# A change to a kernel

A Trainium2 kernel in Tile. Each change is traced through the code before it is run; then its result is given, and at the end why.

## The inputs

From the reference program:

~~~python
D_MODEL = 1024
BATCH = 1
SEQ = 512
DEPTH = 2
GRID_W = 64
CTX_LEN = 256
N_BRANCH = 4
MIX_W = D_MODEL // N_BRANCH
HEAD_DIM = 64
N_HEADS = MIX_W // HEAD_DIM
MLSTM_CHUNK = 128
DECAY_LORA = 32
ICLR_LORA = 32
GATE_LORA = 64
RWKV_GN_EPS = 64e-5
Q_LORA = 192
KV_LORA = 128
QK_NOPE = 64
QK_ROPE = 32
V_HEAD = HEAD_DIM
ROPE_BASE = 10000.0
Q_BLOCK = 128
LRU_C = 8.0
CONV_W = 4
LRU_BLOCKS = N_HEADS
LRU_BS = MIX_W // LRU_BLOCKS
D_FF = 4 * D_MODEL
ALPHA = (2 * DEPTH) ** 0.25
BETA = (8 * DEPTH) ** -0.25
LN_EPS = 1e-5
RMS_EPS = 1e-6
MLSTM_COLS = 4 * MIX_W + 4 * N_HEADS
RWKV_COLS = 3 * MIX_W + 2 * DECAY_LORA + 2 * ICLR_LORA + GATE_LORA
MLA_COLS = Q_LORA + KV_LORA + QK_ROPE
LRU_COLS = MIX_W
IN_WIDTHS = (N_BRANCH * D_MODEL, MLSTM_COLS, RWKV_COLS, MLA_COLS, LRU_COLS)
D_IN = N_BRANCH * D_MODEL + MLSTM_COLS + RWKV_COLS + MLA_COLS + LRU_COLS
kernel_name = 'hybrid_flow_trunk_mlstm_rwkv7_mla_rglru'
~~~

The reference program's inputs, by name, type and shape:

~~~text
x: float32 [1, 512, 1024]
c: float32 [1, 1024]
ctx: float32 [1, 256, 1024]
c_ctx: float32 [1024]
w_mod: float32 [2, 1024, 6144]
b_mod: float32 [2, 6144]
w_in: float32 [2, 1024, 6704]
mlstm_gate_b: float32 [2, 2, 2, 4]
mlstm_norm_g: float32 [2, 256]
rwkv_mu: float32 [2, 960]
rwkv_w0: float32 [2, 2, 256]
rwkv_w2: float32 [2, 2, 32, 256]
rwkv_a0: float32 [2, 2, 256]
rwkv_a2: float32 [2, 2, 32, 256]
rwkv_g2: float32 [2, 64, 256]
rwkv_kk: float32 [2, 256]
rwkv_ka: float32 [2, 256]
rwkv_rk: float32 [2, 4, 64]
rwkv_gn_g: float32 [2, 256]
mla_qn_g: float32 [2, 192]
mla_kvn_g: float32 [2, 128]
mla_wuq: float32 [2, 192, 384]
mla_wuk: float32 [2, 128, 256]
mla_wuv: float32 [2, 128, 256]
lru_conv_w: float32 [2, 4, 256]
lru_conv_b: float32 [2, 256]
lru_wa: float32 [2, 2, 4, 64, 64]
lru_ba: float32 [2, 2, 256]
lru_wx: float32 [2, 2, 4, 64, 64]
lru_bx: float32 [2, 2, 256]
lru_lambda: float32 [2, 2, 256]
w_branch: float32 [2, 4, 256, 1024]
w_out: float32 [2, 1024, 1024]
ln1_g: float32 [2, 1024]
ln1_b: float32 [2, 1024]
w_ff1: float32 [2, 1024, 4096]
w_ff2: float32 [2, 4096, 1024]
ln2_g: float32 [2, 1024]
ln2_b: float32 [2, 1024]
~~~

## The kernel

This version passes the check below. Parts that the changes do not touch are left out, as marked.

~~~python
from contextlib import ExitStack
import numpy as np
import concourse.bass as bass
import concourse.bacc as bacc
import concourse.tile as tile
from concourse import mybir
from concourse.bass_utils import run_bass_kernel_spmd
F32 = mybir.dt.float32
F32R = mybir.dt.float32r
BF16 = mybir.dt.bfloat16
AF = mybir.ActivationFunctionType
ALU = mybir.AluOpType
AX = mybir.AxisListType
PSUM = bass.MemoryType.PSUM
DRAM = bass.MemoryType.DRAM
D = 1024
NCTX = 256
NLAT = 512
T = NCTX + NLAT
DEPTH = 2
MIX = 256
ALPHA = (2 * DEPTH) ** 0.25
EXPMH = float(np.exp(-0.5))
VEC = {}
# ... lines 25 to 29 left out
]:
    VEC[_name] = (_n, _w)
    _n += _w
NVEC = _n
SMC = {}
# ... lines 35 to 38 left out
NSM = _n
CST = {}
_n = 0
for _name, _w in [
    ("ident", 128), ("bones", 128), ("ones", 128), ("msc", 256), ("lev", 160), ("id32", 32),
    ("rope", 769), ("rst64", 64 * 2 + 1), ("selmod", 2),
]:
    CST[_name] = (_n, _w)
    _n += _w
NCST = _n
IP = dict(r0=32, k0=33, v0=34, r1=35, k1=36, v1=37, wdad=38, cqgd=39, lru0=40, lru1=41, cq0=42, ckv=43, mix2=44,
          mq0=45, mk0=46, mv0=47, mo0=48, mq1=49, mk1=50, mv1=51, mo1=52)
NIP = 53
# ... lines 52 to 78 left out
def _swap(idx):
    return idx[8:16] + idx[0:8] + idx[24:32] + idx[16:24]
def _constants():
# ... lines 82 to 90 left out
    m1 = np.where(isrho, s >= t, s > t)
# ... lines 92 to 94 left out
    for l in range(5):
        b = 1 << l
        m = ((tt // b) ^ (ss // b)) == 1
        lev.append(np.where(m, -1.0 if l == 0 else 1.0, 0.0))
    put("lev", np.concatenate(lev, 1).astype(np.float32))
    put("id32", (tt == ss).astype(np.float32))
    rope = np.zeros((128, 769), np.float32)
    rope[0:64] = (np.arange(769) % 128 != 0).astype(np.float32)[None]
    q = 8
    inv = (1.0 / (np.float32(10000.0) ** (np.arange(q, dtype=np.float32) / np.float32(q)))).astype(np.float32)
    row = np.repeat(np.arange(NLAT // 64, dtype=np.float32), 64)
    col = np.tile(np.arange(64, dtype=np.float32), NLAT // 64)
    ar = (row[:, None] * inv).astype(np.float32)
    ac = (col[:, None] * inv).astype(np.float32)
    rope[64:96, 0:NLAT] = np.concatenate([np.cos(ar), np.cos(ar), np.cos(ac), np.cos(ac)], 1).T
    rope[96:128, 0:NLAT] = np.concatenate([-np.sin(ar), np.sin(ar), -np.sin(ac), np.sin(ac)], 1).T
    put("rope", rope)
    put("rst64", np.broadcast_to((np.arange(129) % 64 != 0).astype(np.float32)[None], (128, 129)))
    sel = np.zeros((4, 2), np.float32)
    sel[0, 0] = sel[2, 0] = 1.0
    sel[1, 1] = sel[3, 1] = 1.0
    put("selmod", sel)
    return c
def _kblocks(w):
    k, n = w.shape
    return w.reshape(k // 128, 128, n // 128, 128).transpose(2, 1, 0, 3)
def _layout(inp):
# ... lines 122 to 125 left out
    a["cc"] = np.stack([g["c"][0], g["c_ctx"]], 1).reshape(8, 128, 2).transpose(1, 0, 2)
    a["wmod"] = g["w_mod"].reshape(DEPTH, 2, 4, 128, 24, 256).transpose(0, 4, 1, 3, 2, 5)
    cols = _inproj_columns()
    win = np.zeros((DEPTH, NIP, 128, 8, 128), np.float32)
    for i in range(NIP):
        ix = np.array(cols[i])
# ... lines 132 to 140 left out
    def pv(name, arr):
        n = arr.shape[1] // 128
        vec[:, :, VEC[name][0]:VEC[name][0] + n] = arr.reshape(DEPTH, n, 128).transpose(0, 2, 1)
# ... lines 144 to 198 left out
    a["mml"] = np.concatenate([np.where(i[:, None] <= i[None, :], 0.0, -1e30),
                               np.where(i[:, None] >= i[None, :], 0.0, -1e30)], 1).astype(np.float32)
    return {k: np.ascontiguousarray(v) for k, v in a.items()}
GC = 2
A, B = slice(0, 64), slice(64, 128)
CTX, LAT = (0, NCTX), (NCTX, T)
NF, NK = 15, 19
RATE = (0.3, 2.0)
class Trunk:
    def __init__(self, tc, ins, out, dbg=None, depth=DEPTH, stop=None):
        self.tc, self.nc, self.ins, self.out = tc, tc.nc, ins, out
        self.dbg = dbg or {}
        self.depth = depth
        self.stop = stop
    def dump(self, name, ap):
        if name in self.dbg:
            self.nc.sync.dma_start(self.dbg[name], ap)
    def c(self, name, rows=slice(0, 128), a=0, b=None):
        o, w = CST[name]
        return self.cst[rows, o + a:o + (w if b is None else b)]
    def v(self, name, i=0, rows=slice(0, 128)):
        o = VEC[name][0] + i
        return self.vec[rows, o:o + 1]
    def dv(self, name, i=0, rows=slice(0, 128)):
        o = self.dvo[name] + i
        return self.dvec[rows, o:o + 1]
    def bias(self, val):
        i = self.bidx[val]
        return self.cbias[:, i:i + 1]
    def f(self, nm, shape=(128, T), dt=F32):
        return self.sp.tile(list(shape), dt, tag="f", name=nm, bufs=NF)
    def k(self, nm, shape=(128, T), dt=F32):
        return self.sp.tile(list(shape), dt, tag="k", name=nm, bufs=NK)
    def sbt(self, nm, shape, tag=None, bufs=1, dt=F32):
        return self.sp.tile(list(shape), dt, tag=tag or nm, name=nm, bufs=bufs)
    def fp(self, nm):
        return self.pp.tile([128, 512], F32, tag="fp", name=nm, bufs=2)
    def kp(self, nm):
        return self.pp.tile([128, 512], F32, tag="kp", name=nm, bufs=2)
    def split(self, hi, lo, src):
        self.nc.scalar.activation(hi, src, AF.Copy)
        self.nc.vector.tensor_tensor(lo, src, hi.bitcast(F32), op=ALU.subtract)
    def run(self):
        nc, tc = self.nc, self.tc
        with ExitStack() as ctx:
            pool = lambda name, **k: ctx.enter_context(tc.tile_pool(name=name, bufs=1, **k))
            self.cp = pool("const")
            self.wp = pool("weights")
            self.hp = pool("acts")
            self.sp = pool("slots")
            self.dram = pool("dram", space=DRAM)
            self.l = 0
            self.modulation()
            self.mods = [self.cp.tile([128, 48, 2], F32, name=f"mod{l}") for l in range(self.depth)]
            self.vecs = [self.cp.tile([128, NVEC], F32, name=f"vec{l}") for l in range(self.depth)]
            self.cst = self.cp.tile([128, NCST], F32, name="cst")
            self.cbias = self.cp.tile([128, 6], F32, name="cbias")
            self.bidx = {}
            for i, val in enumerate((1e-12, 1.0, 1e-5, 1e-6, 64e-5, 1e-5 / (ALPHA * ALPHA))):
                nc.vector.memset(self.cbias[:, i:i + 1], val)
                self.bidx[val] = i
            self.xd = self.dram.tile([128, 8, T], F32, name="xd")
            self.od = self.dram.tile([4, 128, 2, T], F32, name="od")
            self.rkv = self.dram.tile([128, 3, T], F32, name="rkv")
            self.su = self.dram.tile([2, 36, T], F32, name="su")
            for l in range(self.depth):
                self.layer(l)
                if self.stop is not None and self.stop[0] == l:
                    return
    def load_w(self, src, key=None):
        nc = self.nc
        if key is not None and key in self.wcache:
            return self.wcache[key]
        raw = self.wp.tile([128, 1024], F32, tag="wraw", bufs=2, name="wraw")
        nc.sync.dma_start(raw, src)
        hi = self.wp.tile([128, 1024], F32R, tag="whi", bufs=2, name="whi")
        lo = self.wp.tile([128, 1024], F32R, tag="wlo", bufs=2, name="wlo")
        self.split(hi, lo, raw)
        w = (hi.rearrange("p (k m) -> p k m", m=128), lo.rearrange("p (k m) -> p k m", m=128))
        self.wcache = dict(list(self.wcache.items())[-1:])
        self.wcache[key if key is not None else object()] = w
        return w
    wcache = {}
    def ps_full(self):
        return self.pp.tile([128, 1024], F32, tag="m2", name="m2", bufs=2 if self.full else 1), 256
    def ps_one(self, a0, wide=False):
        tags = (["m2"] if self.full else ["m1", "m1"]) + (["fp"] if wide else [])
        tags += ["m2"] if wide and not self.full else []
        tag = tags[self.rr % len(tags)]
        self.rr += 1
        n = {"m2": 2 if self.full else 1, "m1": 2, "fp": 2}[tag]
        t = self.pp.tile([128, 1024 if tag == "m2" else 512], F32, tag=tag, name=tag, bufs=n)
        return t[:, 0:512], -a0
    rr = 0
    def ps_for(self, rngs, wide=False):
        return self.ps_full() if len(rngs) == 2 else self.ps_one(rngs[0][0], wide)
    def ranges(self, full):
        return [CTX, LAT] if full else [LAT]
    pe = 0.0
    def mm(self, out, lhsT, rhs, start, stop):
        n = int(np.prod(out.shape[1:]))
        w = max(0.107, n * 0.00042) if rhs.dtype in (F32R, BF16) else max(0.107, n * 0.00168)
        self.pe += w * (1.0 if lhsT.shape[0] > 64 else 0.7)
        self.nc.tensor.matmul(out, lhsT=lhsT, rhs=rhs, start=start, stop=stop)
    def mm32(self, out, lhsT, rhs, row, col):
        self.pe += 0.035
        self.nc.tensor.matmul(out, lhsT=lhsT, rhs=rhs, start=True, stop=True, tile_position=(32 * row, 32 * col))
    def tr(self, out, src, ident):
        self.pe += 0.22
        self.nc.tensor.transpose(out, src, ident)
    def tick(self, latency=1.0):
        return latency
    def mm3(self, ps, off, w, ks, act, aks, rngs):
        nc = self.nc
        (whi, wlo), (ahi, alo) = w, act
        n = len(ks)
        for i, (k, ak) in enumerate(zip(ks, aks)):
            for j, (ww, aa) in enumerate(((whi, ahi), (whi, alo), (wlo, ahi))):
                for a, b in rngs:
                    self.mm(ps[:, a + off:b + off], lhsT=ww[:, k, :], rhs=aa[ak][:, a:b],
                                     start=(i == 0 and j == 0), stop=(i == n - 1 and j == 2))
    def mmf(self, ps, lhsT, rhs_fn, rngs, off, start=True, stop=True):
        for a, b in rngs:
            self.mm(ps[:, a + off:b + off], lhsT=lhsT, rhs=rhs_fn(a, b), start=start, stop=stop)
    def inproj(self, name, full):
        i = IP[name] if isinstance(name, str) else name
        w = self.load_w(self.ins["win"][self.l, i])
        ps, off = self.ps_for(self.ranges(full))
        self.mm3(ps, off, w, range(8), self.h, range(8), self.ranges(full))
        return ps, off
    def modulation(self):
        nc = self.nc
        ccs = self.cp.tile([128, 8, 2], F32, name="ccs")
        nc.sync.dma_start(ccs, self.ins["cc"])
        th = self.cp.tile([128, 8, 2], F32, name="ccth")
        nc.scalar.activation(th, ccs, AF.Tanh, scale=0.5)
        nc.vector.tensor_scalar(th, th, 0.5, 0.5, op0=ALU.mult, op1=ALU.add)
        nc.vector.tensor_tensor(ccs, th, ccs, op=ALU.mult)
        sr = self.cp.tile([128, 8, 128], F32R, name="ccsr")
        z = self.cp.tile([128, 128], F32, name="zeros")
        nc.gpsimd.memset(z, 0.0)
        nc.vector.tensor_copy(sr, z.unsqueeze(1).to_broadcast([128, 8, 128]))
        nc.vector.tensor_copy(sr[:, :, 0:2], ccs)
        nc.vector.tensor_tensor(sr[:, :, 2:4], ccs, sr[:, :, 0:2].bitcast(F32), op=ALU.subtract)
        self.sr = sr
    def mod_block(self, l, blk):
        nc = self.nc
        ps = self.fp("pmod")
        for half in range(2):
            hi, lo = self.load_w(self.ins["wmod"][l, blk, half])
            hi, lo = (z.rearrange("p (k a) m -> p k (a m)", a=2) for z in (hi, lo))
            for k in range(4):
                for j, w in enumerate((hi, lo)):
                    self.mm(ps[:, 0:256], lhsT=self.sr[:, 4 * half + k, :], rhs=w[:, k, :],
                                     start=(half == 0 and k == 0 and j == 0), stop=(half == 1 and k == 3 and j == 1))
        row = self.cp.tile([128, 256], F32, tag="modrow", name="modrow", bufs=2)
        nc.scalar.activation(row, ps[:, 0:256], AF.Copy)
        pq = self.fp("pq")
        for half in range(2):
            self.mm(pq[:, 2 * half:2 * half + 2], lhsT=row[:, 128 * half:128 * half + 128],
                    rhs=self.c("selmod"), start=True, stop=True)
        j = 2 * blk
        o = VEC["b_mod"][0] + j
        nc.vector.tensor_tensor(self.mods[l][:, j:j + 2, :], pq[:, 0:4].rearrange("p (a b) -> p a b", b=2),
                                self.vecs[l][:, o:o + 2].unsqueeze(2).to_broadcast([128, 2, 2]), op=ALU.add)
    def layer(self, l):
        nc, tc = self.nc, self.tc
        self.l = l
        full = self.full = l < DEPTH - 1
        with ExitStack() as ctx:
            self.pp = ctx.enter_context(tc.tile_pool(name=f"psum{l}", bufs=1, space=PSUM, reuse_waits="tile"))
            self.vec = self.vecs[l]
            self.mod = self.mods[l]
            if l == 0:
                nc.sync.dma_start(self.vecs[0], self.ins["vec"][0])
                nc.sync.dma_start(self.cst, self.ins["cst"])
                for blk in range(8):
                    self.mod_block(0, blk)
                for j in range(1, self.depth):
                    nc.sync.dma_start(self.vecs[j], self.ins["vec"][j])
            self.derived()
            if l == 0:
                self.first_h()
            self.todo = [(m, b) for m in range(l, self.depth) for b in range(24) if (m, b) not in self.moddone]
            self.moddone |= set(self.todo)
            self.mixers()
            if self.stop == (l, "mix"):
                return
            self.merge_last()
            self.post(l)
    moddone = {(0, b) for b in range(8)}
    def more_mod(self, n):
        for _ in range(min(n, len(self.todo))):
            self.mod_block(*self.todo.pop(0))
    def derived(self):
        nc = self.nc
        self.dvo = {}
        n = 0
        for nm, w in [("hmu", 8), ("omu", 8), ("w0h", 4), ("a0h", 4), ("kaA", 2), ("kaB", 2), ("bah", 4), ("bxh", 4),
                      ("sl", 4), ("slh", 4), ("mngh", 2), ("tmp", 12), ("hs1", 16), ("hb1", 16), ("hs2", 16), ("hb2", 16),
                      ("gm1", 16), ("gm2", 16)]:
            self.dvo[nm] = n
            n += w
        self.dvec = self.cp.tile([128, n], F32, tag="dvec", name="dvec", bufs=2)
        V = lambda nm: self.vec[:, VEC[nm][0]:VEC[nm][0] + VEC[nm][1]]
        Dv = lambda nm, w: self.dvec[:, self.dvo[nm]:self.dvo[nm] + w]
        self.Dv2 = lambda nm: Dv(nm, 16).rearrange("p (a b) -> p a b", b=2)
        ts = lambda o, i, a, b: nc.vector.tensor_scalar(o, i, a, b, op0=ALU.mult, op1=ALU.add)
        ts(Dv("hmu", 8), V("mu"), 0.5, 0.0)
        ts(Dv("omu", 8), V("mu"), -1.0, 1.0)
        ts(Dv("w0h", 4), V("w0"), 0.5, 0.0)
        ts(Dv("a0h", 4), V("a0"), 0.5, 0.0)
        ts(Dv("kaA", 2), V("ka"), -0.5, 1.0)
        ts(Dv("kaB", 2), V("ka"), 0.5, 0.0)
        ts(Dv("bah", 4), V("ba"), 0.5, 0.0)
        ts(Dv("bxh", 4), V("bx"), 0.5, 0.0)
        ts(Dv("mngh", 2), V("mng"), 0.5, 0.0)
        t = Dv("tmp", 12)
        nc.vector.scalar_tensor_tensor(t[:, 0:4], V("lam"), -1.0, V("lam"), op0=ALU.mult, op1=ALU.min)
        nc.scalar.activation(t[:, 4:8], t[:, 0:4], AF.Exp)
        nc.scalar.activation(t[:, 8:12], t[:, 4:8], AF.Ln, bias=self.bias(1.0))
        nc.vector.tensor_scalar(t[:, 0:4], V("lam"), -1.0, 0.0, op0=ALU.mult, op1=ALU.max)
        nc.vector.tensor_tensor(t[:, 0:4], t[:, 0:4], t[:, 8:12], op=ALU.add)
        ts(Dv("sl", 4), t[:, 0:4], 8.0, 0.0)
        ts(Dv("slh", 4), t[:, 0:4], 4.0, 0.0)
    def norm_scales(self, which):
        nc = self.nc
        if which == 1:
            m, sh, sc, gt = self.mod, 24, 32, 16
        else:
            m, sh, sc, gt = (self.mods[self.l + 1] if self.l + 1 < self.depth else None), 0, 8, 40
        gm = self.Dv2(f"gm{which}")
        nc.vector.tensor_scalar(gm, self.mod[:, gt:gt + 8, :], 1.0 / ALPHA, 0.0, op0=ALU.mult, op1=ALU.add)
        if m is None:
            return
        V = lambda nm: self.vec[:, VEC[nm][0]:VEC[nm][0] + 8].unsqueeze(2).to_broadcast([128, 8, 2])
        g, b = self.Dv2(f"hs{which}"), self.Dv2(f"hb{which}")
        nc.vector.tensor_scalar(g, m[:, sc:sc + 8, :], 1.0, 1.0, op0=ALU.mult, op1=ALU.add)
        nc.vector.tensor_tensor(b, g, V(f"ln{which}_b"), op=ALU.mult)
        nc.vector.tensor_tensor(b, b, m[:, sh:sh + 8, :], op=ALU.add)
        nc.vector.tensor_tensor(g, g, V(f"ln{which}_g"), op=ALU.mult)
    def new_h(self):
        t = lambda nm: [self.hp.tile([128, T], F32R, tag="h", name=nm, bufs=16) for _ in range(8)]
        self.h = (t("hhi"), t("hlo"))
    def first_h(self):
        nc = self.nc
        sc = self.Dv2("hs2")
        nc.vector.tensor_scalar(sc, self.mod[:, 8:16, :], 1.0, 1.0, op0=ALU.mult, op1=ALU.add)
        self.new_h()
        for k in range(8):
            xt = self.f("xt")
            nc.sync.dma_start(xt, self.ins["xT"][:, k, :])
            h32 = self.f("h32")
            for (a, b), j in ((LAT, 0), (CTX, 1)):
                nc.vector.tensor_scalar(h32[:, a:b], xt[:, a:b], sc[:, k, j:j + 1], self.mod[:, k, j:j + 1],
                                        op0=ALU.mult, op1=ALU.add)
            self.split(self.h[0][k], self.h[1][k], h32)
    def mixers(self):
        nc = self.nc
        self.cqgd = self.k("cqgd")
        if self.l == 0:
            self.mml = self.cp.tile([128, 2, 128], F32, name="mml")
            nc.sync.dma_start(self.mml, self.ins["mml"].rearrange("p (d k) -> p d k", d=2))
        self.smr = self.k("smr")
        nc.sync.dma_start(self.smr, self.ins["sm"][self.l, :, 0:768])
        threads = [[self.rwkv(), 0.0, RATE[0]], [self.foreground(), 0.0, RATE[1]]]
        filler = self.filler()
        now = 0.0
        self.pe = 0.0
        while threads or filler:
            ready = [t for t in threads if t[1] <= now]
            if ready:
                t = ready[0]
                try:
                    latency = next(t[0])
                    now += self.pe
                    t[1] = now + latency * t[2]
                except StopIteration:
                    threads.remove(t)
            elif filler:
                try:
                    next(filler)
                    now += self.pe
                except StopIteration:
                    filler = None
            else:
                now = min(t[1] for t in threads)
            self.pe = 0.0
    def foreground(self):
        yield from self.lru()
        yield from self.mla()
        yield from self.mlstm()
        self.z = [None] * 8
        for n in (3, 2, 0):
            yield from self.gates(n, n == 3)
    def filler(self):
        yield from self.second_pair()
        while self.todo:
            self.more_mod(1)
            yield
    def store_o(self, n, t, o):
        self.nc.sync.dma_start(self.od[n, :, t, :] if self.full else self.od[n, :, t, 256:768],
                               o if self.full else o[:, 256:768])
        self.dump(f"o{n}{t}_{self.l}", o)
    def gates(self, n, first):
        nc = self.nc
        full = self.full
        q0 = 0 if full else 256
        R = self.ranges(full)
        ohi, olo = [None] * 2, [None] * 2
        for t in range(2):
            ot = self.f("ot")
            nc.sync.dma_start(ot[:, q0:T], self.od[n, :, t, q0:T])
            ohi[t], olo[t] = self.f("ohi", dt=F32R), self.f("olo", dt=F32R)
            self.split(ohi[t][:, q0:T], olo[t][:, q0:T], ot[:, q0:T])
        for dt in range(8):
            raw = self.wp.tile([128, 256], F32, tag="wbraw", bufs=2, name="wbraw")
            nc.sync.dma_start(raw, self.ins["wbr"][self.l, n, dt])
            hi = self.wp.tile([128, 256], F32R, tag="wbhi", bufs=2, name="wbhi")
            lo = self.wp.tile([128, 256], F32R, tag="wblo", bufs=2, name="wblo")
            self.split(hi, lo, raw)
            wb = tuple(z.rearrange("p (k m) -> p k m", m=128) for z in (hi, lo))
            ps, off = self.inproj(8 * n + dt, full)
            th = self.f("gth")
            nc.scalar.activation(th[:, q0:T], ps[:, q0 + off:T + off], AF.Tanh, scale=0.5)
            ps, off = self.ps_for(R)
            self.mm3(ps, off, wb, range(2), (ohi, olo), range(2), R)
            if first:
                self.z[dt] = self.f("z")
            dst = self.z[dt] if first else th
            nc.vector.scalar_tensor_tensor(dst[:, q0:T], th[:, q0:T], 1.0, ps[:, q0 + off:T + off], op0=ALU.add, op1=ALU.mult)
            if not first:
                nc.gpsimd.tensor_tensor(self.z[dt][:, q0:T], self.z[dt][:, q0:T], th[:, q0:T], op=ALU.add)
            yield self.tick()
    def merge_last(self):
        nc = self.nc
        q0 = 0 if self.full else 256
        self.zs = ([], [])
        for dt, _ in enumerate(self.gates(1, False)):
            al = self.k if dt < 5 else self.f
            hi, lo = al("zhi", dt=F32R), al("zlo", dt=F32R)
            z = self.z[dt]
            nc.scalar.activation(hi[:, q0:T], z[:, q0:T], AF.Copy, scale=0.5)
            nc.vector.scalar_tensor_tensor(lo[:, q0:T], z[:, q0:T], 0.5, hi[:, q0:T].bitcast(F32),
                                           op0=ALU.mult, op1=ALU.subtract)
            self.zs[0].append(hi)
            self.zs[1].append(lo)
        self.z = None
    def post(self, l):
        nc = self.nc
        full = self.full
        q0 = 0 if full else 256
        allr = self.ranges(full)
        groups = [(LAT, 0), (CTX, 1)] if full else [((256, 512), 0), ((512, 768), 0)]
        nredo = 3 if full else 5
        while self.todo:
            self.more_mod(1)
        self.norm_scales(1)
        self.norm_scales(2)
        x = []
        for et in range(8):
            x.append(self.f("x"))
            nc.sync.dma_start(x[et][:, q0:T], self.ins["xT"][:, et, q0:T] if l == 0 else self.xd[:, et, q0:T])
        def proj(srcs, act, which, last):
            gm = self.Dv2(f"gm{which}")
            if last:
                self.new_h_next = None
            gens = []
            for gi, (rng, col) in enumerate(groups if last else [(None, None)]):
                ets = list(range(8))
                if gi == 1:
# ... lines 570 to 590 left out
        for _ in gens[0]:
            pass
        def ff1(q, i, fa, rr):
            w = self.load_w(self.ins["wf1"][l, 8 * q + i], ("1", q, i))
            ps, off = self.ps_for(rr, True)
            self.mm3(ps, off, w, range(8), self.h, range(8), rr)
            a, b = rr[0][0], rr[-1][1]
            rl = self.k("rl")
            nc.scalar.activation(rl[:, a:b], ps[:, a + off:b + off], AF.Relu)
            nc.gpsimd.tensor_tensor(rl[:, a:b], rl[:, a:b], rl[:, a:b], op=ALU.mult)
            self.split(fa[0][i][:, a:b], fa[1][i][:, a:b], rl[:, a:b])
# ... lines 602 to 622 left out
    def stats(self, rng):
        return [self.k("s1"), self.k("s2"), rng]
    def add_stat(self, s, x, n):
        a, b = s[2]
        e = n % 2
        eng = (self.nc.gpsimd, self.nc.vector)[e]
        if n < 2:
            s.append(x)
        elif n < 4:
            eng.tensor_tensor(s[e][:, a:b], s[3 + e][:, a:b], x[:, a:b], op=ALU.add)
        else:
            eng.tensor_tensor(s[e][:, a:b], s[e][:, a:b], x[:, a:b], op=ALU.add)
    def layer_norm(self, x, s, rng, col, which):
# ... lines 636 to 639 left out
        R = slice(a, b)
        nxt = which == 1 or l + 1 < self.depth
        ps = self.fp("pmu")[:, 0:n]
# ... lines 643 to 654 left out
        ps = self.fp("pvar")[:, 0:n]
# ... lines 656 to 680 left out
    def lru(self):
        nc = self.nc
        f3 = self.f
        W = [(0, 256), (256, 768)]
        for t in range(2):
            ps, off = self.inproj(f"lru{t}", True)
            up = f3("lrup", (128, 773))
            nc.gpsimd.memset(up[:, 0:2], 0.0)
            nc.gpsimd.memset(up[:, 258:260], 0.0)
            nc.gpsimd.memset(up[:, 772:773], 0.0)
            lw = f3("lruw")
            nc.sync.dma_start(lw[:, 0:512], self.ins["lruw"][self.l, :, 512 * t:512 * t + 512])
            nc.scalar.activation(up[:, 2:258], ps[:, 256:512], AF.Copy)
            nc.scalar.activation(up[:, 260:772], ps[:, 512:1024], AF.Copy)
            yield self.tick()
            xc = f3("xc")
            for (a, b), o in (((0, 256), 0), ((256, 768), 2)):
                nc.vector.tensor_scalar(xc[:, a:b], up[:, a + o:b + o], self.v("conv_w", t), self.v("conv_b", t),
                                        op0=ALU.mult, op1=ALU.add)
                for j in range(1, 4):
                    nc.vector.scalar_tensor_tensor(xc[:, a:b], up[:, a + o + j:b + o + j], self.v("conv_w", 2 * j + t),
                                                   xc[:, a:b], op0=ALU.mult, op1=ALU.add)
            hs = []
            for d in range(2):
                g = []
                for gi in range(2):
                    c0 = (d * 2 + gi) * 128
                    ps, off = self.ps_full()
                    self.mmf(ps, lw[:, c0:c0 + 128], lambda a, b: xc[:, a:b], W, off)
                    th = f3("lth")
                    nc.scalar.activation(th, ps[:, 256:1024], AF.Tanh, bias=self.dv(("bah", "bxh")[gi], 2 * d + t), scale=0.5)
                    g.append(th)
                s = f3("ls")
                nc.vector.tensor_scalar(s, g[0], self.dv("slh", 2 * d + t), self.dv("slh", 2 * d + t), op0=ALU.mult, op1=ALU.add)
                tq = f3("ltq")
                nc.scalar.activation(tq, s, AF.Tanh)
                a_ = f3("la")
                nc.scalar.activation(a_, s, AF.Exp, scale=-1.0)
                nc.vector.tensor_scalar(tq, tq, 1e-18, None, op0=ALU.max)
                l1 = f3("ll1")
                nc.scalar.activation(l1, tq, AF.Ln, scale=2.0)
                nc.scalar.activation(tq, tq, AF.Ln, bias=self.bias(1.0))
                nc.vector.tensor_tensor(l1, l1, tq, op=ALU.subtract)
                nc.scalar.activation(l1, l1, AF.Exp, scale=0.5)
                nc.vector.scalar_tensor_tensor(tq, g[1], 1.0, xc, op0=ALU.add, op1=ALU.mult)
                nc.vector.scalar_tensor_tensor(tq, tq, 0.5, l1, op0=ALU.mult, op1=ALU.mult)
                hh = f3("lh")
                if d == 0:
                    nc.vector.tensor_tensor_scan(hh, a_, tq, 0.0, op0=ALU.mult, op1=ALU.add)
                else:
                    nc.vector.tensor_tensor_scan(hh[:, 0:256][:, ::-1], a_[:, 0:256][:, ::-1], tq[:, 0:256][:, ::-1],
                                                 0.0, op0=ALU.mult, op1=ALU.add)
                    nc.vector.tensor_tensor_scan(hh[:, 256:768][:, ::-1], a_[:, 256:768][:, ::-1],
                                                 tq[:, 256:768][:, ::-1], hh[:, 0:1], op0=ALU.mult, op1=ALU.add)
                hs.append(hh)
                yield self.tick()
            nc.vector.tensor_tensor(hs[0], hs[0], hs[1], op=ALU.add)
            self.store_o(3, t, hs[0])
            yield self.tick()
    def mla(self):
        nc = self.nc
        full = self.full
        f3 = self.f
        R = self.ranges(full)
        q0 = 0 if full else 256
        W = self.ranges(True)
        w1, w2 = f3("mlaw1"), f3("mlaw2")
        nc.sync.dma_start(w1, self.ins["sm"][self.l, :, 768:1536])
        nc.sync.dma_start(w2, self.ins["sm"][self.l, :, 1536:2304])
        def rms(parts, n, g, rngs, lo):
            sq = f3("sq")
            ps, off = self.ps_for(rngs)
# ... lines 753 to 763 left out
        A = slice(0, 128)
        L = slice(0, 64)
        ps, off = self.inproj("ckv", True)
# ... lines 767 to 770 left out
        ps, off = self.inproj("cq0", full)
# ... lines 772 to 775 left out
        ps, off = self.inproj("mix2", True)
# ... lines 777 to 845 left out
    def rope(self, ps, off, dst, rngs):
        nc = self.nc
        P, S = slice(64, 96), slice(96, 128)
        if len(rngs) == 2:
            nc.scalar.activation(dst[P, 0:256], ps[P, off:off + 256], AF.Copy)
        lat = slice(256 + off, 768 + off)
        tmp = self.f("frope")[:, 0:NLAT]
        nc.vector.tensor_tensor(dst[P, 256:768], ps[P, lat], self.c("rope", P, 0, NLAT), op=ALU.mult)
        nc.vector.tensor_tensor(tmp[P], ps[S, lat], self.c("rope", S, 0, NLAT), op=ALU.mult)
        nc.vector.tensor_tensor(dst[P, 256:768], dst[P, 256:768], tmp[P], op=ALU.add)
    def mlstm(self):
        nc = self.nc
        full = self.full
        f3 = self.f
        G = slice(0, 36)
        W = self.ranges(True)
# ... lines 862 to 897 left out
        m1 = c6(m[R1], 0)
# ... lines 899 to 925 left out
    def mlstm_pair(self, pair, tk):
        nc = self.nc
        full = self.full
        f3 = self.f
        W = self.ranges(True)
        q0 = 0 if full else 256
        c0 = q0 // 128
        fp = self.fp
        ps, off = self.inproj(f"mk{pair}", True)
# ... lines 935 to 937 left out
        ps, off = self.inproj(f"mv{pair}", True)
# ... lines 939 to 944 left out
        for src, dst in ((k, kt), (v, vt)):
# ... lines 946 to 954 left out
        ps, off = self.inproj(f"mq{pair}", full)
# ... lines 956 to 958 left out
        ps, off = self.inproj(f"mo{pair}", full)
# ... lines 960 to 1064 left out
        yield self.tick()
    def shifted(self, name, idx, dst, full=True, tmp=None):
        nc = self.nc
        tmp = tmp or self.k
        ps, off = self.inproj(name, full)
        pad = tmp("kpad", (128, 772))
        lo = 0 if full else 256
# ... lines 1072 to 1083 left out
        nc.vector.tensor_tensor(dst[:, 256:768], dst[:, 256:768], tmp[:, 257:769], op=ALU.add)
    def rwkv(self):
        nc = self.nc
        full = self.full
        lo = 0 if full else 256
        wd = self.k("kwdad")
        for p in range(2):
            r, k, v = self.k("kr"), self.k("kk"), self.k("kv")
            if p == 0:
                self.shifted("r0", 0, r, full)
                yield 8.0
                self.shifted("cqgd", 7, self.cqgd, full)
                nc.scalar.activation(self.cqgd[B, lo:T], self.cqgd[B, lo:T], AF.Tanh, scale=0.5)
                nc.vector.tensor_scalar(self.cqgd[B, lo:T], self.cqgd[B, lo:T], 0.5, 0.5, op0=ALU.mult, op1=ALU.add)
                yield 8.0
                self.shifted("wdad", 6, wd)
                for d in range(2):
                    x = slice(64 * d, 64 * d + 32)
                    nc.scalar.activation(wd[x], wd[x], AF.Tanh)
                yield 8.0
                self.shifted("k0", 1, k)
                yield 8.0
                self.shifted("v0", 2, v)
                yield 8.0
            else:
                for i, (t, a) in enumerate(((r, lo), (k, 0), (v, 0))):
                    nc.sync.dma_start(t[:, a:T], self.rkv[:, i, a:T])
                yield 5.0
            yield from self.rwkv_pair(p, wd, r, k, v)
    def second_pair(self):
        nc = self.nc
        for i, nm in enumerate(("r1", "k1", "v1")):
            f = self.full or i > 0
            lo = 0 if f else 256
            t = self.f("rkv")
            self.shifted(nm, 3 + i, t, f, self.f)
            nc.sync.dma_start(self.rkv[:, i, lo:T], t[:, lo:T])
            yield self.tick()
    def rwkv_pair(self, p, wd, r, k, v):
        nc = self.nc
        full = self.full
        W = self.ranges(True)
        R = self.ranges(full)
        q0 = 0 if full else 256
        t3 = self.k
        kp = self.kp
        def bones(x, a, b, lhsT=None):
            ps = kp("kpw")[:, 0:b - a]
            self.mm(ps, lhsT=self.c("bones") if lhsT is None else lhsT, rhs=x[:, a:b], start=True, stop=True)
            return ps
# ... lines 1134 to 1148 left out
        S = self.sbt("kS", [128, 2, 64], bufs=2)
# ... lines 1150 to 1153 left out
        for i in range(ng):
# ... lines 1155 to 1158 left out
            for st in range(GC):
                S = self.rwkv_step(un, plan[i], (st, GC - 1 - st), y, S, full or i >= ngc, written,
# ... lines 1161 to 1183 left out
    def rwkv_prep(self, p, pos, wd, r, k, v, kk, un, prev, last):
        nc = self.nc
        N2 = 2 * GC
        NT = 64 * GC
# ... lines 1188 to 1191 left out
        def both(ap):
            return ap.rearrange("p (w t) -> p w t", t=NT)[:, w0:stop:step, :].rearrange("p d (c k) -> p d c k", k=64)
        kp = self.kp
        gs = [self.k("kg") for _ in range(4)]
        tA, tB, tC = (self.k("kt") for _ in range(3))
        wide = lambda t: t[:, 0:128 * N2].rearrange("p (n k) -> p n k", k=128)
# ... lines 1198 to 1200 left out
        KR, SA, SB, BT = (wide(t) for t in gs)
# ... lines 1202 to 1204 left out
        BK = wide(tC)
# ... lines 1206 to 1215 left out
        nc.vector.tensor_tensor_scan(dk(c)[:, 0], self.c("rst64", a=0, b=NT), dk(lw)[:, 0], 0.0, op0=ALU.mult, op1=ALU.add)
        nc.vector.tensor_tensor_scan(dk(c)[:, 1][:, ::-1], self.c("rst64", a=1, b=NT + 1)[:, ::-1], dk(lw)[:, 1][:, ::-1], 0.0,
                                     op0=ALU.mult, op1=ALU.add)
# ... lines 1219 to 1235 left out
        nc.vector.tensor_tensor(dc(c), dc(c), m.unsqueeze(3).to_broadcast([128, 2, GC, 64]), op=ALU.subtract)
# ... lines 1237 to 1290 left out
        V, VT, P = (small(tB, i) for i in range(3))
        Q = [slice(32 * q, 32 * q + 32) for q in range(4)]
        U = (SA, SA, SB, SB)
        half = lambda q: slice(32 * (q % 2), 32 * (q % 2) + 32)
# ... lines 1295 to 1339 left out
    def rwkv_step(self, u, pos, ci, y, S, need_y, written, last):
        nc = self.nc
        kp = self.kp
        cd = [d * GC + ci[d] for d in range(2)]
        s3 = lambda ap: ap[:, 0:128].rearrange("p (a b) -> p a b", b=64)
        sel = lambda ap: ap[:, cd[0]:cd[1] + 1:cd[1] - cd[0], :]
        WA, WB = u["WA"], u["WB"]
# ... lines 1347 to 1351 left out
        X_ = self.sbt("kX", [128, 2, 64], bufs=2)
        nc.vector.tensor_tensor(X_, sel(u["I"]), s3(px), op=ALU.add)
        pq = kp("kpq")
# ... lines 1355 to 1359 left out
        nc.scalar.activation(sel(WB)[B], s3(pq)[B], AF.Copy, scale=-1.0)
# ... lines 1361 to 1388 left out
_OUT = (128, 8, NLAT)
def kernel(**inputs):
    arrays = _layout(inputs)
    nc = bacc.Bacc("TRN2", target_bir_lowering=False, num_devices=1)
    ins = {k: nc.dram_tensor(k, v.shape, F32, kind="ExternalInput").ap() for k, v in arrays.items()}
    out = nc.dram_tensor("out", _OUT, F32, kind="ExternalOutput").ap()
    with tile.TileContext(nc) as tc:
        Trunk(tc, ins, out).run()
    r = run_bass_kernel_spmd(nc, [arrays], core_ids=[0])
    o = np.asarray(r.results[0]["out"])
    return np.ascontiguousarray(o.transpose(2, 1, 0).reshape(1, NLAT, D))
~~~

## The check

Each version is built for the chip and then run in the instruction-level simulator with its race detector on. The run must end, and the outputs must be finite and agree with the reference within bounds. A version can fail by a data race, a semaphore race, a deadlock, NaN or inf, wrong values, a read of memory that it has not written, or a refusal by the build. The simulator fills memory that was never written with NaN and refuses most reads of bytes that still belong to an earlier tile. Tile gives a tile its slot at its first write; tiles of one tag take their slots in the order in which the code first writes them, while other ready work may be reordered; a deadlock over slots is found when the kernel is built.

## Change 1, to the kernel above

~~~diff
--- before.py
+++ after.py
@@ -41,7 +41,7 @@
 _n = 0
 for _name, _w in [
     ("ident", 128), ("bones", 128), ("ones", 128), ("msc", 256), ("lev", 160), ("id32", 32),
-    ("rope", 769), ("rst64", 64 * 2 + 1), ("selmod", 2),
+    ("rope", 769), ("rst64", 64 * 2 + 1), ("selmod", 8),
 ]:
     CST[_name] = (_n, _w)
     _n += _w
@@ -110,9 +110,10 @@
     rope[96:128, 0:NLAT] = np.concatenate([-np.sin(ar), np.sin(ar), -np.sin(ac), np.sin(ac)], 1).T
     put("rope", rope)
     put("rst64", np.broadcast_to((np.arange(129) % 64 != 0).astype(np.float32)[None], (128, 129)))
-    sel = np.zeros((4, 2), np.float32)
-    sel[0, 0] = sel[2, 0] = 1.0
-    sel[1, 1] = sel[3, 1] = 1.0
+    sel = np.zeros((128, 8), np.float32)
+    for b in range(4):
+        sel[32 * b, 2 * b] = sel[32 * b + 2, 2 * b] = 1.0
+        sel[32 * b + 1, 2 * b + 1] = sel[32 * b + 3, 2 * b + 1] = 1.0
     put("selmod", sel)
     return c
 def _kblocks(w):
@@ -202,8 +203,11 @@
 GC = 2
 A, B = slice(0, 64), slice(64, 128)
 CTX, LAT = (0, NCTX), (NCTX, T)
-NF, NK = 15, 19
-RATE = (0.3, 2.0)
+NF, NK = 16, 19
+NW = 3, 2
+NB = 2
+PACE = ((0.3, 2, 1), (0.3, 2, 1))
+MODS = 20
 class Trunk:
     def __init__(self, tc, ins, out, dbg=None, depth=DEPTH, stop=None):
         self.tc, self.nc, self.ins, self.out = tc, tc.nc, ins, out
@@ -235,9 +239,9 @@
         return self.pp.tile([128, 512], F32, tag="fp", name=nm, bufs=2)
     def kp(self, nm):
         return self.pp.tile([128, 512], F32, tag="kp", name=nm, bufs=2)
-    def split(self, hi, lo, src):
+    def split(self, hi, lo, src, eng=None):
         self.nc.scalar.activation(hi, src, AF.Copy)
-        self.nc.vector.tensor_tensor(lo, src, hi.bitcast(F32), op=ALU.subtract)
+        (eng or self.nc.vector).tensor_tensor(lo, src, hi.bitcast(F32), op=ALU.subtract)
     def run(self):
         nc, tc = self.nc, self.tc
         with ExitStack() as ctx:
@@ -260,35 +264,35 @@
             self.xd = self.dram.tile([128, 8, T], F32, name="xd")
             self.od = self.dram.tile([4, 128, 2, T], F32, name="od")
             self.rkv = self.dram.tile([128, 3, T], F32, name="rkv")
+            self.zd = self.dram.tile([128, 8, T], F32, name="zd")
             self.su = self.dram.tile([2, 36, T], F32, name="su")
             for l in range(self.depth):
                 self.layer(l)
                 if self.stop is not None and self.stop[0] == l:
                     return
-    def load_w(self, src, key=None):
+    def load_w(self, src, key=None, eng=None):
         nc = self.nc
         if key is not None and key in self.wcache:
             return self.wcache[key]
-        raw = self.wp.tile([128, 1024], F32, tag="wraw", bufs=2, name="wraw")
+        raw = self.wp.tile([128, 1024], F32, tag="wraw", bufs=NW[0], name="wraw")
         nc.sync.dma_start(raw, src)
-        hi = self.wp.tile([128, 1024], F32R, tag="whi", bufs=2, name="whi")
-        lo = self.wp.tile([128, 1024], F32R, tag="wlo", bufs=2, name="wlo")
-        self.split(hi, lo, raw)
+        lo = self.wp.tile([128, 1024], F32R, tag="wlo", bufs=NW[1], name="wlo")
+        hi = self.wp.tile([128, 1024], F32R, tag="whi", bufs=NW[1], name="whi")
+        self.split(hi, lo, raw, eng)
         w = (hi.rearrange("p (k m) -> p k m", m=128), lo.rearrange("p (k m) -> p k m", m=128))
         self.wcache = dict(list(self.wcache.items())[-1:])
         self.wcache[key if key is not None else object()] = w
         return w
     wcache = {}
     def ps_full(self):
-        return self.pp.tile([128, 1024], F32, tag="m2", name="m2", bufs=2 if self.full else 1), 256
+        return self.pp.tile([128, 1024], F32, tag="m2", name="m2", bufs=2), 256
     def ps_one(self, a0, wide=False):
-        tags = (["m2"] if self.full else ["m1", "m1"]) + (["fp"] if wide else [])
-        tags += ["m2"] if wide and not self.full else []
+        tags = ("m2", "fp", "m2", "kp") if wide else ("m2", "m2", "fp") if self.gating else ("m2",)
         tag = tags[self.rr % len(tags)]
         self.rr += 1
-        n = {"m2": 2 if self.full else 1, "m1": 2, "fp": 2}[tag]
-        t = self.pp.tile([128, 1024 if tag == "m2" else 512], F32, tag=tag, name=tag, bufs=n)
+        t = self.pp.tile([128, 1024 if tag == "m2" else 512], F32, tag=tag, name=tag, bufs=2)
         return t[:, 0:512], -a0
+    gating = False
     rr = 0
     def ps_for(self, rngs, wide=False):
         return self.ps_full() if len(rngs) == 2 else self.ps_one(rngs[0][0], wide)
@@ -334,33 +338,50 @@
         nc.scalar.activation(th, ccs, AF.Tanh, scale=0.5)
         nc.vector.tensor_scalar(th, th, 0.5, 0.5, op0=ALU.mult, op1=ALU.add)
         nc.vector.tensor_tensor(ccs, th, ccs, op=ALU.mult)
-        sr = self.cp.tile([128, 8, 128], F32R, name="ccsr")
-        z = self.cp.tile([128, 128], F32, name="zeros")
-        nc.gpsimd.memset(z, 0.0)
-        nc.vector.tensor_copy(sr, z.unsqueeze(1).to_broadcast([128, 8, 128]))
+        self.sr = self.cp.tile([128, 256], F32R, name="ccsr")
+        z = self.f("zeros")
+        nc.gpsimd.memset(z[:, 0:256], 0.0)
+        nc.vector.tensor_copy(self.sr, z[:, 0:256])
+        sr = self.sr[:, 96:128].rearrange("p (k m) -> p k m", m=4)
         nc.vector.tensor_copy(sr[:, :, 0:2], ccs)
         nc.vector.tensor_tensor(sr[:, :, 2:4], ccs, sr[:, :, 0:2].bitcast(F32), op=ALU.subtract)
-        self.sr = sr
-    def mod_block(self, l, blk):
-        nc = self.nc
-        ps = self.fp("pmod")
-        for half in range(2):
-            hi, lo = self.load_w(self.ins["wmod"][l, blk, half])
-            hi, lo = (z.rearrange("p (k a) m -> p k (a m)", a=2) for z in (hi, lo))
-            for k in range(4):
-                for j, w in enumerate((hi, lo)):
-                    self.mm(ps[:, 0:256], lhsT=self.sr[:, 4 * half + k, :], rhs=w[:, k, :],
-                                     start=(half == 0 and k == 0 and j == 0), stop=(half == 1 and k == 3 and j == 1))
-        row = self.cp.tile([128, 256], F32, tag="modrow", name="modrow", bufs=2)
-        nc.scalar.activation(row, ps[:, 0:256], AF.Copy)
-        pq = self.fp("pq")
-        for half in range(2):
-            self.mm(pq[:, 2 * half:2 * half + 2], lhsT=row[:, 128 * half:128 * half + 128],
-                    rhs=self.c("selmod"), start=True, stop=True)
-        j = 2 * blk
-        o = VEC["b_mod"][0] + j
-        nc.vector.tensor_tensor(self.mods[l][:, j:j + 2, :], pq[:, 0:4].rearrange("p (a b) -> p a b", b=2),
-                                self.vecs[l][:, o:o + 2].unsqueeze(2).to_broadcast([128, 2, 2]), op=ALU.add)
+        self.todo = [(m, b) for m in range(self.depth) for b in range(24)]
+        self.modq = []
+    def more_mod(self, n):
+        nc = self.nc
+        for _ in range(min(n, len(self.todo))):
+            l, blk = self.todo.pop(0)
+            b = blk % 4
+            ps = self.fp("pmod")
+            for half in range(2):
+                hi, lo = self.load_w(self.ins["wmod"][l, blk, half])
+                hi, lo = (z.rearrange("p (k a) m -> p k (a m)", a=2) for z in (hi, lo))
+                for k in range(4):
+                    o = 96 + 16 * half + 4 * k - 32 * b
+                    for j, w in enumerate((hi, lo)):
+                        self.mm(ps[:, 0:256], lhsT=self.sr[:, o:o + 128], rhs=w[:, k, :],
+                                start=(half == 0 and k == 0 and j == 0), stop=(half == 1 and k == 3 and j == 1))
+            self.end_mod()
+            if b == 0:
+                self.modrow = self.cp.tile([128, 256], F32, tag="modrow", name="modrow", bufs=2)
+            rows = slice(32 * b, 32 * b + 4) if b else slice(0, 128)
+            nc.scalar.activation(self.modrow[rows], ps[rows, 0:256], AF.Copy)
+            if b == 3:
+                self.modq.append((l, blk - 3, self.modrow))
+    def end_mod(self):
+        nc = self.nc
+        for l, blk, row in self.modq:
+            pq = self.fp("pq")
+            for half in range(2):
+                self.mm(pq[:, 8 * half:8 * half + 8], lhsT=row[:, 128 * half:128 * half + 128], rhs=self.c("selmod"),
+                        start=True, stop=True)
+            j = 2 * blk
+            o = VEC["b_mod"][0] + j
+            nc.vector.tensor_tensor(self.mods[l][:, j:j + 8, :].rearrange("p (b a) v -> p b a v", a=2),
+                                    pq[:, 0:16].rearrange("p (a b v) -> p b a v", a=2, v=2),
+                                    self.vecs[l][:, o:o + 8].rearrange("p (b a) -> p b a", a=2).unsqueeze(3)
+                                    .to_broadcast([128, 4, 2, 2]), op=ALU.add)
+        self.modq = []
     def layer(self, l):
         nc, tc = self.nc, self.tc
         self.l = l
@@ -372,24 +393,18 @@
             if l == 0:
                 nc.sync.dma_start(self.vecs[0], self.ins["vec"][0])
                 nc.sync.dma_start(self.cst, self.ins["cst"])
-                for blk in range(8):
-                    self.mod_block(0, blk)
+                self.more_mod(8)
+                self.end_mod()
                 for j in range(1, self.depth):
                     nc.sync.dma_start(self.vecs[j], self.ins["vec"][j])
             self.derived()
             if l == 0:
                 self.first_h()
-            self.todo = [(m, b) for m in range(l, self.depth) for b in range(24) if (m, b) not in self.moddone]
-            self.moddone |= set(self.todo)
             self.mixers()
             if self.stop == (l, "mix"):
                 return
             self.merge_last()
             self.post(l)
-    moddone = {(0, b) for b in range(8)}
-    def more_mod(self, n):
-        for _ in range(min(n, len(self.todo))):
-            self.mod_block(*self.todo.pop(0))
     def derived(self):
         nc = self.nc
         self.dvo = {}
@@ -448,11 +463,10 @@
         for k in range(8):
             xt = self.f("xt")
             nc.sync.dma_start(xt, self.ins["xT"][:, k, :])
-            h32 = self.f("h32")
             for (a, b), j in ((LAT, 0), (CTX, 1)):
-                nc.vector.tensor_scalar(h32[:, a:b], xt[:, a:b], sc[:, k, j:j + 1], self.mod[:, k, j:j + 1],
+                nc.vector.tensor_scalar(xt[:, a:b], xt[:, a:b], sc[:, k, j:j + 1], self.mod[:, k, j:j + 1],
                                         op0=ALU.mult, op1=ALU.add)
-            self.split(self.h[0][k], self.h[1][k], h32)
+            self.split(self.h[0][k], self.h[1][k], xt)
     def mixers(self):
         nc = self.nc
         self.cqgd = self.k("cqgd")
@@ -461,61 +475,65 @@
             nc.sync.dma_start(self.mml, self.ins["mml"].rearrange("p (d k) -> p d k", d=2))
         self.smr = self.k("smr")
         nc.sync.dma_start(self.smr, self.ins["sm"][self.l, :, 0:768])
-        threads = [[self.rwkv(), 0.0, RATE[0]], [self.foreground(), 0.0, RATE[1]]]
-        filler = self.filler()
+        self.z = []
+        pace = PACE[0 if self.full else 1]
+        threads = [[self.rwkv(), 0.0, pace[0]], [self.foreground(), 0.0, pace[1]], [self.filler(), 0.0, pace[2]]]
         now = 0.0
-        self.pe = 0.0
-        while threads or filler:
+        while threads:
             ready = [t for t in threads if t[1] <= now]
-            if ready:
-                t = ready[0]
-                try:
-                    latency = next(t[0])
-                    now += self.pe
-                    t[1] = now + latency * t[2]
-                except StopIteration:
-                    threads.remove(t)
-            elif filler:
-                try:
-                    next(filler)
-                    now += self.pe
-                except StopIteration:
-                    filler = None
-            else:
+            if not ready:
                 now = min(t[1] for t in threads)
+                continue
+            t = ready[0]
             self.pe = 0.0
+            try:
+                latency = next(t[0])
+                now += self.pe
+                t[1] = now + latency * t[2]
+            except StopIteration:
+                threads.remove(t)
     def foreground(self):
+        self.lru_done = False
         yield from self.lru()
+        self.lru_done = True
         yield from self.mla()
         yield from self.mlstm()
-        self.z = [None] * 8
-        for n in (3, 2, 0):
-            yield from self.gates(n, n == 3)
+        for n in (2, 0):
+            yield from self.gates(n)
     def filler(self):
         yield from self.second_pair()
-        while self.todo:
+        n = MODS if self.full else 99
+        while self.todo and n > 0 and not self.lru_done:
             self.more_mod(1)
-            yield
+            n -= 1
+            yield self.tick()
+        while not self.lru_done:
+            yield 10.0
+        yield from self.gates(3, True)
+        while self.todo and n > 0:
+            self.more_mod(1)
+            n -= 1
+            yield self.tick()
     def store_o(self, n, t, o):
         self.nc.sync.dma_start(self.od[n, :, t, :] if self.full else self.od[n, :, t, 256:768],
                                o if self.full else o[:, 256:768])
         self.dump(f"o{n}{t}_{self.l}", o)
-    def gates(self, n, first):
+    def gates(self, n, first=False):
         nc = self.nc
         full = self.full
         q0 = 0 if full else 256
         R = self.ranges(full)
         ohi, olo = [None] * 2, [None] * 2
         for t in range(2):
+            ohi[t], olo[t] = self.f("ohi", dt=F32R), self.f("olo", dt=F32R)
             ot = self.f("ot")
             nc.sync.dma_start(ot[:, q0:T], self.od[n, :, t, q0:T])
-            ohi[t], olo[t] = self.f("ohi", dt=F32R), self.f("olo", dt=F32R)
             self.split(ohi[t][:, q0:T], olo[t][:, q0:T], ot[:, q0:T])
         for dt in range(8):
             raw = self.wp.tile([128, 256], F32, tag="wbraw", bufs=2, name="wbraw")
             nc.sync.dma_start(raw, self.ins["wbr"][self.l, n, dt])
-            hi = self.wp.tile([128, 256], F32R, tag="wbhi", bufs=2, name="wbhi")
-            lo = self.wp.tile([128, 256], F32R, tag="wblo", bufs=2, name="wblo")
+            lo = self.wp.tile([128, 256], F32R, tag="wblo", bufs=NB, name="wblo")
+            hi = self.wp.tile([128, 256], F32R, tag="wbhi", bufs=NB, name="wbhi")
             self.split(hi, lo, raw)
             wb = tuple(z.rearrange("p (k m) -> p k m", m=128) for z in (hi, lo))
             ps, off = self.inproj(8 * n + dt, full)
@@ -523,18 +541,20 @@
             nc.scalar.activation(th[:, q0:T], ps[:, q0 + off:T + off], AF.Tanh, scale=0.5)
             ps, off = self.ps_for(R)
             self.mm3(ps, off, wb, range(2), (ohi, olo), range(2), R)
+            nc.vector.scalar_tensor_tensor(th[:, q0:T], th[:, q0:T], 1.0, ps[:, q0 + off:T + off], op0=ALU.add, op1=ALU.mult)
             if first:
-                self.z[dt] = self.f("z")
-            dst = self.z[dt] if first else th
-            nc.vector.scalar_tensor_tensor(dst[:, q0:T], th[:, q0:T], 1.0, ps[:, q0 + off:T + off], op0=ALU.add, op1=ALU.mult)
-            if not first:
+                nc.sync.dma_start(self.zd[:, dt, q0:T], th[:, q0:T])
+            else:
+                if len(self.z) == dt:
+                    self.z.append(self.f("z"))
+                    nc.sync.dma_start(self.z[dt][:, q0:T], self.zd[:, dt, q0:T])
                 nc.gpsimd.tensor_tensor(self.z[dt][:, q0:T], self.z[dt][:, q0:T], th[:, q0:T], op=ALU.add)
             yield self.tick()
     def merge_last(self):
         nc = self.nc
         q0 = 0 if self.full else 256
         self.zs = ([], [])
-        for dt, _ in enumerate(self.gates(1, False)):
+        for dt, _ in enumerate(self.gates(1)):
             al = self.k if dt < 5 else self.f
             hi, lo = al("zhi", dt=F32R), al("zlo", dt=F32R)
             z = self.z[dt]
@@ -551,8 +571,7 @@
         allr = self.ranges(full)
         groups = [(LAT, 0), (CTX, 1)] if full else [((256, 512), 0), ((512, 768), 0)]
         nredo = 3 if full else 5
-        while self.todo:
-            self.more_mod(1)
+        self.end_mod()
         self.norm_scales(1)
         self.norm_scales(2)
         x = []
~~~

### Trace

1. The hunks in order.
 - `selmod` widens from 2 to 8 columns and is rebuilt over 128 rows.
 - `NF` goes 15 to 16, `NW = 3, 2`, and `NB`, `PACE`, `MODS = 20` are new.
 - `split` and `load_w` gain `eng`. Tag `wraw` gets 3 buffers, and `lo`/`hi` swap declaration order.
 - DRAM tile `zd` is new.
 - PSUM: `m1` goes, `m2` always has 2 buffers, and wide `ps_one` rotates m2, fp, m2, kp.
 - `modulation`: `ccsr` becomes [128, 256], the zeros come from tag f, and `todo` and `modq` start here.
 - `mod_block` becomes `more_mod` plus `end_mod`, finishing four blocks at a time.
 - `layer` calls `more_mod(8)` and `end_mod()`, and `moddone` goes.
 - `first_h` works in place in `xt`.
 - `mixers` schedules three threads, `filler` takes over gates(3), and `gates` passes its first product through `zd`.
 - `post` replaces `while self.todo: self.more_mod(1)` by `self.end_mod()`.

2. Does the wider `selmod` fit its users? The constant width is 8 and `c("selmod")` gives [128, 8]. Output column 2b+v sums rows 32b+v and 32b+2+v. The builder's `put` is left out; the array is full height, so no row depends on a default. The operand is float32 like `row`, a legal pair.

3. Do the sliding windows of `self.sr` stay inside 256 columns? The data sits in columns 96 to 127, four per k. With `o = 96 + 16 * half + 4 * k - 32 * b`:
 - b=0, half=0, k=0 gives o=96, window 96 to 223, rows 0-3 = k 0.
 - b=1, half=1, k=0 gives o=80, and rows 32-35 take columns 112-115, which is k index 4.
 - b=3, half=0, k=0 gives o=0, and rows 96-99 take columns 96-99.
 - b=0, half=1, k=3 gives o=124, end 252.
 All lie inside. All 256 columns were zeroed by the `tensor_copy` before the data went in, so the other output rows hold finite values of neighbouring k.

4. Are all rows of `modrow` written before `end_mod` multiplies them? For b=0, `rows` is 0 to 127, so everything is written. For b=1, 2, 3 rows 32-35, 64-67 and 96-99 are replaced. The leftover rows meet zeros of `selmod` and are finite. `end_mod` for the old row precedes the next `modrow` tile, and two buffers suffice.

5. Index check in `end_mod`. `pq` column 8*half + 2b + v is viewed "(a b v) -> b a v" with a=2, b=4, v=2. The target `j + 2b + a` takes half as a, matching the former 2*blk + half. The second half's `start=True` clears bits of the bank and leaves data, as the Trainium skill's PSUM page states, and nothing accumulates afterwards. The values are right.

6. PSUM banks: m2 is 2 x 2 = 4, fp 2, kp 2, total 8. This fits both layers. `gating` stays False, so a narrow `ps_one` uses m2 only. `pmod` and `pq` are now live together, which fills both fp slots. A thread holding an fp tile across a yield would be a hazard; the mlstm and mla bodies that could do so are partly left out, so nothing is concluded.

7. SBUF growth: wraw +4096, one f slot about +3104, `ccsr` -3072, `zeros` -512, cst +24, so about 3.6 KiB per partition. `NVEC` and some `sbt` tiles are left out, so no total can be formed.

8. Does `zd` get written before it is read? `gates(3, True)` starts once `lru_done` is set and stores each `th`. The foreground reads `zd` in gates(2), after mla and mlstm. Tile tracks the DRAM tile's dependencies in emission order. The exact interleaving depends on left-out yields, but the filler has only eight short ticks to run while those two mixers proceed. No fault is seen.

9. `first_h` in place: each range of `xt` is read and written elementwise by one VectorE instruction with identical patterns, then `split` reads it. The two ranges LAT and CTX are disjoint. Nothing is lost there.

10. How many modulation blocks exist when `post` of layer 0 runs? `todo` starts with 48 entries, (0,0)..(0,23), (1,0)..(1,23). `more_mod(8)` pops (0,0) to (0,7) and `end_mod()` flushes them, so mods[0] columns 0 to 15 are ready for `first_h`. In layer 0's filler `n = MODS` = 20, shared by both loops because n is not reset. First trip pops (0,8); the sixteenth pops (0,23); the seventeenth to twentieth pop (1,0), (1,1), (1,2), (1,3). At n = 0 both loops end with 20 entries left, beginning at (1,4).

11. What does layer 0's `post` then read? `self.end_mod()` flushes (1, 0, row), which writes mods[1] columns 0 to 7. `norm_scales(1)` reads mods[0] columns 16-39, all written by blocks 8 to 19. `norm_scales(2)` picks `self.mods[self.l + 1]` with `sh, sc = 0, 8`. It reads `m[:, sc:sc + 8, :]`, columns 8 to 15 of mods[1], and `m[:, sh:sh + 8, :]`, columns 0 to 7.

12. Who writes columns 8 to 15 of mods[1]? Column 2*blk + half makes them blocks (1,4) to (1,7), flushed only as a group after (1,7). The only printed callers of `more_mod` are `layer` for l == 0 and `filler`. The removed `while self.todo` loop in `post` was what drained the rest. Layer 1's filler, with n = 99, reaches (1,4) only after layer 0's `post`. In program order, `nc.vector.tensor_scalar(g, m[:, sc:sc + 8, :], 1.0, 1.0, ...)` comes ahead of the only write. Tile cannot order a read behind a writer traced later.

13. Could another tile's leftover or an earlier write cover those bytes? `mods` are distinct names in `cp` and no memset touches them. The tile has its slot through the write of columns 0 to 7, but the other bytes are fresh. A left-out line would have to call `more_mod` in layer 0 at least four times; none is printed. The resulting scale g would feed layer 1's h through layer norm.

14. Weighing. The read in `norm_scales(2)` of layer 0 happens on every schedule and follows from the count 8 + 20 = 28 against the 32 blocks required. The fp pairing and f-slot pressure are only possible and rest on unseen bodies. The forecast is a read of never-written columns 8 to 15 of mods[1].

Verdict before the run: it reads memory that it has not written, or goes out of bounds (chance of passing: 6 in 100).

### Result

The version read memory that it had not written, or went out of bounds.

~~~text
RuntimeError: Attempt to read data for sbuf tensor mod1_82 (id: 11) accessed memory that's uninitialized
~~~

## Trying a fix

Step 12 of the trace found this. The message's `mod1_82` is the `mods[1]` tile: 8 + 20 blocks end at (1,3), so columns 8 to 15 are unwritten when `norm_scales(2)` reads them. The repair must supply 32 blocks, hence `MODS = 24`, and all 24 are popped in layer 0's filler.

~~~diff
--- before.py
+++ after.py
@@ -208,5 +208,5 @@
 NB = 2
 PACE = ((0.3, 2, 1), (0.3, 2, 1))
-MODS = 20
+MODS = 24
 class Trunk:
     def __init__(self, tc, ins, out, dbg=None, depth=DEPTH, stop=None):
~~~

Layer 0 pops blocks up to (1,7), and the `end_mod` in `post` flushes that complete group before `norm_scales(2)` reads it. Sixteen blocks remain for layer 1, whose limit of 99 covers them. No tile or buffer is added. Four more filler turns shift the interleaving of the threads, which could expose a slot deadlock or a later fault that the first run never reached; with the earlier build having passed, that is the smaller risk. Chance of passing: 88 in 100.

The patched version passed the check.

The run confirms that 32 blocks before `norm_scales(2)` are enough, for the check's build and simulator; the patched version was not run on a chip. The patch cures the fault: columns 8 to 15 of `mods[1]` now get their writer first. Four blocks move from layer 1's filler to layer 0's; the rest of the change stays. Another place is `post`, which could call `more_mod(4)` before `self.end_mod()`.

## Why change 1 failed

The rule comes from the code and the message: for a VectorE read like this one, bytes must be written by earlier traced work before they are read.

In the kernel before the change the same read was covered by the old filler's uncapped `while self.todo:`, which `mixers` ran to its end before `post`.

A chip would be harmed too: by the code's order it would scale layer 1's input with leftover SBUF bytes (not run).

The trace in hindsight. The forecast before the first run was right, by the real cause; steps 10 to 12 decided it.

Step 12 is false in "The removed `while self.todo` loop in `post` was what drained the rest": the old filler's own `while self.todo:` had emptied the list before `post`, so the old loop in `post` found 0 entries. The cap `n` is what left 20; had the loop in `post` stayed, it would have drained these.

Step 13 is false in "at least four times": `more_mod` takes a count, so one call of `more_mod(4)` would supply the four blocks.

Steps 2, 6, 7, 8 and 13 touch left-out lines. The fp-slot doubt of step 6 is settled for the build and simulator, since the patched version keeps the same `pmod` and `pq` order; so are the space question of step 7 and the `zd` order of step 8. For the fp slots and the `zd` order this holds with the patched version's `PACE` and `MODS`, since both depend on how the threads interleave.

To carry over. When a loop that drained a work list is capped or removed, count the items emitted before each consumer, including whole-group flushes, and compare with the highest index the consumer reads, here the next layer's columns.
